# A change to a kernel

A Trainium2 kernel in raw Bass. Each change is traced through the code before it is run; then its result is given, and at the end why.

## The inputs

From the reference program:

~~~python
D_MODEL = 2048
BATCH = 1
SEQ = 256
DEPTH = 1
HEAD_DIM = 64
D_MIX = D_MODEL
N_MIX_HEADS = D_MIX // HEAD_DIM
N_CONV_GROUPS = N_MIX_HEADS // 4
N_FOX_HEADS = (N_MIX_HEADS - N_CONV_GROUPS) // 2
N_NSA_HEADS = N_MIX_HEADS - N_CONV_GROUPS - N_FOX_HEADS
NSA_GROUP = 4
N_NSA_KV = N_NSA_HEADS // NSA_GROUP
D_FOX = N_FOX_HEADS * HEAD_DIM
D_NSA = N_NSA_HEADS * HEAD_DIM
D_NSA_KV = N_NSA_KV * HEAD_DIM
D_CONV = N_CONV_GROUPS * HEAD_DIM
IN_SPLITS = (D_FOX, D_FOX, D_FOX, N_FOX_HEADS,
             D_NSA, D_NSA_KV, D_NSA_KV, D_NSA_KV, D_NSA_KV, D_NSA_KV, D_NSA_KV, 3 * N_NSA_HEADS,
             D_CONV, D_CONV)
D_IN = sum(IN_SPLITS)
D_FF = 4 * D_MODEL
Q_BLOCK = 128
CMP_LEN = 32
CMP_STRIDE = 16
SEL_LEN = 64
N_SEL = 16
WINDOW = 512
CONV_WIDTH = 31
N_BUCKETS = 32
MAX_DISTANCE = 128
EPS = 1e-6
NEG = -1e30
BIG = 1e9
kernel_name = "hybrid_fox_nsa_conformer_adaln_trunk"
_drawn_inputs = setup_inputs
def setup_inputs(seed: int = 0) -> dict:
    key = jax.random.key(seed)
    ks = jax.random.split(key, 24)
    n = jax.random.normal
    f32 = jnp.float32
    L, Dh = CMP_LEN, HEAD_DIM
    return {
        "x": n(ks[0], (BATCH, SEQ, D_MODEL), f32),
        "c": n(ks[1], (BATCH, D_MODEL), f32),
        "w_mod": n(ks[2], (DEPTH, D_MODEL, 6 * D_MODEL), f32) * (0.5 * D_MODEL ** -0.5),
        "b_mod": n(ks[3], (DEPTH, 6 * D_MODEL), f32) * 0.02,
        "norm1_g": 1.0 + 0.05 * n(ks[4], (DEPTH, D_MODEL), f32),
        "w_in": n(ks[5], (DEPTH, D_MODEL, D_IN), f32) * D_MODEL ** -0.5,
        "b_f": jax.random.uniform(ks[6], (DEPTH, N_FOX_HEADS), f32, 3.0, 6.0),
        "w_cmp_k": n(ks[7], (DEPTH, L, Dh, Dh), f32) * (L * Dh) ** -0.5,
        "w_cmp_v": n(ks[8], (DEPTH, L, Dh, Dh), f32) * (L * Dh) ** -0.5,
        "pos_cmp": n(ks[9], (DEPTH, L, Dh), f32) * 0.5,
        "conv_w": n(ks[10], (DEPTH, CONV_WIDTH, D_CONV), f32) * CONV_WIDTH ** -0.5,
        "conv_b": n(ks[11], (DEPTH, D_CONV), f32) * 0.02,
        "conv_ln_g": 1.0 + 0.05 * n(ks[12], (DEPTH, D_CONV), f32),
        "conv_ln_b": n(ks[13], (DEPTH, D_CONV), f32) * 0.02,
        "w_out": n(ks[14], (DEPTH, D_MIX, D_MODEL), f32) * D_MIX ** -0.5,
        "norm2_g": 1.0 + 0.05 * n(ks[15], (DEPTH, D_MODEL), f32),
        "w_mlp1": n(ks[16], (DEPTH, D_MODEL, D_FF), f32) * D_MODEL ** -0.5,
        "w_mlp2": n(ks[17], (DEPTH, D_FF, D_MODEL), f32) * D_FF ** -0.5,
        "rel_bias": n(ks[18], (N_BUCKETS, N_NSA_HEADS), f32) * 0.5,
        "final_g": 1.0 + 0.05 * n(ks[19], (D_MODEL,), f32),
    }
def setup_inputs(seed=0):
    import zlib
    import numpy as np
    out = dict(_drawn_inputs(seed))
    spreads = {}
    factors = {'norm1_g': 6.885,
     'b_f': 4.004,
     'conv_b': 29.718,
     'conv_ln_g': 24.863,
     'conv_ln_b': 62.929,
     'rel_bias': 2.702,
     'norm2_g': 4.973,
     'pos_cmp': 3.029}
    for name, (base, spread) in spreads.items():
        noise = np.random.default_rng([zlib.crc32(name.encode()), seed]).standard_normal(out[name].shape)
        drawn = base * np.exp(spread * noise) if base else spread * noise
        out[name] = __import__('jax').numpy.asarray(drawn.astype(out[name].dtype))
    for name, factor in factors.items():
        out[name] = (out[name] * factor).astype(out[name].dtype)
    return out
~~~

## The kernel

This version passes the check below. Parts that the changes do not touch are left out, as marked.

~~~python
import math
from contextlib import ExitStack
import numpy as np
import concourse.bass as bass
from concourse import mybir
P = 128
D = 2048
S = 256
TT = S // P
KT = D // P
FF = 4 * D
HD = 64
NFOX = 12
NNSA = 12
NKV = 3
NCMP = 15
NCMP0 = 7
CMP_STRIDE = 16
CMP_LEN = 32
# ... lines 20 to 22 left out
GW = 512
TAIL = 176
# ... lines 25 to 29 left out
N_IN = 11
G_OUT = N_IN
G_MLP = G_OUT + 4
N_GROUPS = G_MLP + 8 * QUARTERS
VCOLS = 2 * GW + TAIL
COL_F = 1152
# ... lines 36 to 41 left out
MOD_HEADS = [0, 1, 2, 3, 4, 5, 6, 7] + list(range(16, 36, 2))
MOD_OUT = [2, 2, 2, 0]
# ... lines 44 to 46 left out
def view(ap, dims, shift=0):
    return bass.AP(ap.tensor, ap.offset + shift, [list(ap.ap[0])] + [list(d) for d in dims])
def build(nc, x_d, c_d, wmod_d, bmod_d, n1_d, n2_d, fg_d, main_d, tail_d, bf_d, wck_d, wcv_d, pos_d,
# ... lines 50 to 52 left out
    bias_scratch = nc.dram_tensor("bias_scratch", (NNSA, BPAD), f32, kind="Internal").ap()
    ctx = ExitStack()
    with ctx:
        def sb(name, shape, dt=f32, where=ctx):
# ... lines 57 to 63 stand in the diff
        acc = [sb(f"acc{i}", [P, D]) for i in range(2)]
        ident = sb("ident", [P, P])
        ones = sb("ones", [P, P])
        ones_conv = sb("ones_conv", [P, P])
        tri = sb("tri", [P, P])
        causal = sb("causal", [P, S])
# ... lines 70 to 92 left out
        region = ExitStack()
        act_hi = sb("act_hi", [P, KT, S], f32r, region)
        act_lo = sb("act_lo", [P, KT, S], f32r, region)
        region.close()
        region = ExitStack()
        bias_t = sb("bias_t", [P, NNSA, S], f32, region)
# ... lines 99 to 104 stand in the diff
        x_a = sb("x_a", [P, TT, D], f32, phase)
        xn_t = sb("xn_t", [P, KT, S], f32, phase)
        onehot = sb("onehot", [NB, S], f32, phase)
        bias_p = sb("bias_p", [NNSA, BPAD], f32, phase)
        h_f = [sb(f"h_f{i}", [P, 2 * S], f32, phase) for i in range(2)]
        sq_a = sb("sq_a", [P, D], f32, phase)
        phase.close()
        phase = ExitStack()
        z_t = sb("z_t", [P, 24, S], f32, phase)
        val = sb("val", [P, TT, VCOLS], f32, phase)
        conv_in = sb("conv_in", [P, CT, CONV_W - 1 + S], f32, phase)
# ... lines 116 to 122 stand in the diff
        row_sum = sb("row_sum", [P, 72], f32, phase)
        row_r = sb("row_r", [P, 72], f32, phase)
        log_f = sb("log_f", [P, TT, NFOX], f32, phase)
        lf = [sb(f"lf{i}", [P, TT, NFOX], f32, phase) for i in range(5)]
        gate = sb("gate", [P, TT, 3 * NNSA], f32, phase)
# ... lines 128 to 136 stand in the diff
        phase = ExitStack()
        x2 = sb("x2", [P, TT, D], f32, phase)
        upd = sb("upd", [P, TT * GW], f32, phase)
        y = sb("y", [P, TT, D], f32, phase)
        late = ExitStack()
# ... lines 142 to 146 left out
        relu = sb("relu", [P, 4 * S], f32, phase)
        phase.close()
        y_out = [raw[i] for i in range(4)]
        p_cmp_t = z_t[:, 18:21, :]
# ... lines 151 to 156 stand in the diff
        t_bank = [pair[1][:, 0:GW], pair[1][:, GW:2 * GW]]
        o_bank = [pair[0][:, 0:GW], pair[0][:, GW:2 * GW]]
        small_in = sem("small_in")
        x_in = sem("x_in")
# ... lines 161 to 164 left out
        lo_done = sem("lo_done")
        pe_half = sem("pe_half")
        evac_act = sem("evac_act")
# ... lines 168 to 208 left out
        s_ready = sem("s_ready")
        s_biased = sem("s_biased")
        p_ready = sem("p_ready")
        t_ready = sem("t_ready")
        t_act = sem("t_act")
        t_dve = sem("t_dve")
# ... lines 215 to 224 stand in the diff
        h_hi = sem("h_hi")
        relu_ok = sem("relu_ok")
        u_step = sem("u_step")
        x2_in = sem("x2_in")
        x2_sum = sem("x2_sum")
        fg_in = sem("fg_in")
        y_gain = sem("y_gain")
        y_ok = sem("y_ok")
        y_out_s = sem("y_out_s")
# ... lines 234 to 239 stand in the diff
            def weights(g, q, source=None):
                if isinstance(g, int) and g == 0:
                    sp.wait_ge(mod_step, MOD_FIRST - 4 + q + 2)
                else:
                    sp.wait_ge(lo_done, (g - 1) * 8 + 2 * q + 2)
                if source is None:
                    sp.dma_start(raw[q][:, :], main_d[g * 4 + q, :, :]).then_inc(raw_full[q], 16)
                else:
                    sp.dma_start(raw[q][:, 0:4 * TAIL], source).then_inc(raw_full[q], 16)
            def modulation(m, slot):
                if not (isinstance(m, int) and m < MOD_FIRST + 2):
                    sp.wait_ge(mod_step, m)
                sp.dma_start(mod_raw[slot][:, :], wmod_d[m, :, :]).then_inc(mod_full[slot], 16)
            for m in range(4):
                sp.dma_start(raw[m][:, :], wmod_d[m, :, :]).then_inc(raw_full[m], 16)
            def first_modulation(i):
                for r in range(4):
                    sp.wait_ge(mod_step, i * 4 + (r - 2))
                    sp.dma_start(raw[r][:, :], wmod_d[i * 4 + r, :, :]).then_inc(raw_full[r], 16)
            with sp.Fori(1, 4) as i:
                first_modulation(i)
            for tt in range(TT):
                sp.dma_start(x_a[:, tt, :], x_d[tt * P:(tt + 1) * P, :]).then_inc(x_in, 16)
# ... lines 263 to 265 left out
            for g in range(N_IN):
                for q in range(4):
                    if g == 8:
                        weights(g, q, tail_d[q, :, :])
                    else:
                        weights(g, q)
# ... lines 272 to 280 stand in the diff
            for tt in range(TT):
                sp.dma_start(x2[:, tt, :], x_d[tt * P:(tt + 1) * P, :]).then_inc(x2_in, 16)
            for i in range(1, 4):
                for q in range(4):
                    weights(G_OUT + i, q)
# ... lines 286 to 295 left out
            sp.wait_ge(pe_mod, 5)
            sp.dma_start(acc[1][:, :], fg_d.to_broadcast([P, D])).then_inc(fg_in, 16)
            with sp.Fori(1, QUARTERS) as q:
                mlp_loads(q)
            for i in range(4):
                tt, half = i // 2, i % 2
                sp.wait_ge(y_ok, i + 1)
                sp.dma_start(out_d[tt * P:(tt + 1) * P, half * D // 2:(half + 1) * D // 2],
                             y_out[i][:, 0:D // 2]).then_inc(y_out_s, 16)
            sp.wait_ge(y_out_s, 4 * 16)
        @block.gpsimd
        def _(pool):
# ... lines 308 to 314 left out
            step(nc.gpsimd.affine_select(out=ident[:, :], in_=ident[:, :], compare_op=ALU.not_equal, fill=1.0,
                                         base=0, pattern=[[-1, P]], channel_multiplier=1))
# ... lines 317 to 319 left out
            step(nc.gpsimd.affine_select(out=tri[:, :], in_=tri[:, :], compare_op=ALU.is_ge, fill=0.0,
                                         base=0, pattern=[[1, P]], channel_multiplier=-1))
            step(nc.gpsimd.memset(causal[:, :], 0.0))
            step(nc.gpsimd.affine_select(out=causal[:, :], in_=causal[:, :], compare_op=ALU.is_ge, fill=NEG,
                                         base=P, pattern=[[-1, S]], channel_multiplier=1))
# ... lines 325 to 329 left out
            step(nc.gpsimd.affine_select(out=seen[:, :], in_=seen[:, :], compare_op=ALU.is_ge, fill=0.0,
                                         base=-(CMP_LEN - 1), pattern=[[0, 1]], channel_multiplier=1))
# ... lines 332 to 343 left out
        def _(act):
            A = nc.scalar.activation
# ... lines 346 to 354 left out
            A(c_tmp[:, :], c_col[:, :], ACT.Sigmoid).then_inc(c_sig, 1)
# ... lines 356 to 362 left out
            A(root[:, :], mean_sq[:, :], ACT.Sqrt).then_inc(act_root, 1)
            act.wait_ge(rstd_ok, 1)
            for tt in range(TT):
                A(x_a[:, tt, :], x_a[:, tt, :], ACT.Copy, scale=rstd[:, tt:tt + 1]).then_inc(xn_ok, 1)
            act.wait_ge(bias_ps, 1)
            act.wait_ge(consts, 1)
            A(bias_p[:, P - 1:P - 1 + S], aux[3][0:NNSA, 0:S], ACT.Copy).then_inc(bias_row, 1)
            act.wait_ge(bias_row, 1)
            act.dma_start(bias_scratch[:, :], bias_p[:, :]).then_inc(bias_out, 16)
            for b in range(KT // 2):
                act.wait_ge(xt_ps, b + 1)
                A(xn_t[:, 2 * b:2 * b + 2, :], aux[b % 2][:, :].rearrange("p (k t) -> p k t", k=2),
                  ACT.Copy).then_inc(xt_ok, 1)
# ... lines 376 to 382 left out
            def weight_hi(g, j, width=GW, first=False):
# ... lines 384 to 386 left out
                A(w_hi[j % 4][:, 0:2 * width], block_half(raw, j, width), ACT.Copy).then_inc(hi_done, 1)
            def evacuate(g):
                act.wait_ge(pe_half, 8 * (g + 1))
                if g == 0:
                    A(conv_in[:, :, CONV_W - 1:], pair[0][:, :].rearrange("p (k t) -> p k t", k=CT),
                      ACT.Copy).then_inc(evac_act, 1)
                elif g == 1:
                    A(conv_y[:, :, :], pair[1][:, :].rearrange("p (k t) -> p k t", k=CT),
                      ACT.Sigmoid).then_inc(evac_act, 1)
                elif g < 8:
                    A(z_t[:, 4 * (g - 2):4 * (g - 1), :], pair[g % 2][:, :].rearrange("p (k t) -> p k t", k=4),
                      ACT.Copy, scale=HD ** -0.5 if g < 5 else 1.0).then_inc(evac_act, 1)
                else:
                    at, width = {8: (2 * GW, TAIL), 9: (0, GW), 10: (GW, GW)}[g]
                    A(val[:, :, at:at + width],
                      pair[g % 2][:, :].rearrange("p (t n) -> p t n", t=TT)[:, :, 0:width],
                      ACT.Copy).then_inc(evac_act, 1)
            act.wait_ge(bias_out, 16)
            for g in range(N_IN):
                for j in range(HALVES):
# ... lines 407 to 409 left out
                    if g == 9 and j == 5:
                        act.wait_ge(evac_act, 9)
# ... lines 412 to 414 left out
                        A(lf[1][:, :, :], lf[1][:, :, :], ACT.Exp, scale=-1.0).then_inc(lf_exp, 1)
            evacuate(N_IN - 1)
            act.wait_ge(pe_half, 8 * N_IN)
            act.wait_ge(bias_out, 16)
            diag = bass.AP(bias_scratch.tensor, bias_scratch.offset, [[1, P], [BPAD, NNSA], [1, S]])
            act.dma_start(bias_t[:, :, :], diag).then_inc(bias_in, 16)
# ... lines 421 to 433 stand in the diff
                    A(root_b, var_b, ACT.Sqrt).then_inc(ln_root, 1)
                else:
                    act.wait_ge(ln_y, 1)
                    A(conv_in[:, :, 0:S], conv_y[:, :, :], ACT.Sigmoid).then_inc(ln_sig, 1)
            def attend(a):
                if a < 36:
                    sign = 1.0 if a < NFOX else -1.0
                    act.wait_ge(s_biased, a + 1)
                    A(score[a % 3][:, 0:P], score[a % 3][:, 0:P], ACT.Exp, scale=sign,
                      bias=neg_max[:, 2 * a:2 * a + 1], accum_out=row_sum[:, 2 * a:2 * a + 1])
# ... lines 444 to 456 stand in the diff
                if a == 8:
                    conv_norm(1)
                if a == 26:
                    act.wait_ge(cmp_x, 2)
                    A(p_cmp[:, :, :, 0:16], s_cmp[:, :, :, :], ACT.Exp).then_inc(cmp_exp, 1)
            for b in range(8):
                if b < 6:
                    act.wait_ge(mt_ps, b + 1)
                    A(act_hi[:, 2 * b:2 * b + 2, :], aux[b % 2][:, :].rearrange("p (k t) -> p k t", k=2),
                      ACT.Copy).then_inc(mt_hi, 1)
                else:
                    if b == 6:
                        act.wait_ge(mt_ps, 6)
                    A(act_hi[:, 2 * b:2 * b + 2, :], conv_y[:, 2 * (b - 6):2 * (b - 6) + 2, :],
                      ACT.Copy).then_inc(mt_hi, 1)
# ... lines 472 to 484 left out
            A(root[:, :], mean_sq[:, :], ACT.Sqrt).then_inc(act_root, 1)
# ... lines 486 to 493 left out
            def mlp_quarter(q, first=False, final=False):
                for i in range(8):
                    g = q * 8 + (G_MLP + i)
                    for j in range(HALVES):
                        if j == 4 and 1 <= i <= 4:
# ... lines 499 to 501 left out
                            A(relu[:, :], pair[i % 2][:, :], ACT.Relu).then_inc(evac_act, 1)
# ... lines 503 to 516 left out
            A(root[:, :], mean_sq[:, :], ACT.Sqrt).then_inc(act_root, 1)
        @block.tensor
        def _(pe):
            mm = nc.tensor.matmul
            def transposed_group(g, par, ready, reach):
                for j in range(HALVES):
# ... lines 523 to 525 left out
                    for kk in range(2):
                        k = 2 * j + kk
                        for m in range(4):
                            out = pair[par][:, m * S:(m + 1) * S]
                            cols = slice(kk * GW + m * P, kk * GW + (m + 1) * P)
# ... lines 531 to 537 left out
            def straight_group(g, par, a_hi, a_lo, ready, reach, width=GW):
                for j in range(HALVES):
                    if ready is not None:
                        pe.wait_ge(ready, reach(j))
                    pe.wait_ge(lo_done, g * 8 + (j + 1))
                    for kk in range(2):
                        k = 2 * j + kk
                        for tt in range(TT):
                            out = pair[par][:, tt * GW:tt * GW + width]
                            cols = slice(kk * width, (kk + 1) * width)
# ... lines 548 to 563 left out
            mm(aux[3][0:NNSA, 0:S], rel_t[:, :], onehot[:, :], start=True, stop=True).then_inc(bias_ps, 1)
# ... lines 565 to 582 left out
            with pe.Fori(1, 4) as i:
                for par in range(2):
                    pe.wait_ge(evac_act, i * 2 + (par - 1))
                    transposed_group(i * 2 + par, par, None, None)
            for g in range(8, N_IN):
                pe.wait_ge(evac_act, g - 1)
# ... lines 589 to 593 left out
            for n, base in enumerate((0, HD)):
                out = aux[1 + n][base:base + NFOX, 0:S]
                mm(out[:, 0:P], log_f[:, 0, :], tri[:, :], start=True, stop=True)
                mm(out[:, P:S], log_f[:, 0, :], ones[:, :], start=True, stop=False)
                last = mm(out[:, P:S], log_f[:, 1, :], tri[:, :], start=False, stop=True)
            last.then_inc(f_ps, 1)
# ... lines 600 to 628 stand in the diff
                        last = mm(out[:, at:at + n], pick, f_lo[base:base + NFOX, 0:n], start=False, stop=True)
                last.then_inc(s_ready, 1)
            def transposes(a):
                pe.wait_ge(p_ready, a + 1)
# ... lines 633 to 654 stand in the diff
                    for ct in range(CT):
                        last = mm(aux[3][:, 0:S], ones_conv[:, :], conv_y[:, ct, :], start=ct == 0,
                                  stop=ct == CT - 1)
                    last.then_inc(ln_ps, 1)
# ... lines 659 to 668 left out
                if a == 14:
# ... lines 670 to 678 left out
                    last.then_inc(cmp_ps, 1)
                if a == 18:
                    pe.wait_ge(cmp_sb, 2)
                    for g in range(NKV):
                        last = nc.tensor.transpose(aux[3][:, P + g * HD:P + (g + 1) * HD], v_cmp_t[:, g, :],
                                                   ident[0:HD, 0:HD])
                    last.then_inc(cmp_ps, 1)
                if a == 24:
# ... lines 687 to 698 stand in the diff
                    pe.wait_ge(cmp_exp, 1)
                    if tt:
                        pe.wait_ge(cmp_sb, 5)
                    for g in range(NKV):
                        last = nc.tensor.transpose(
                            aux[3][:, g * P:(g + 1) * P],
                            p_cmp[:, tt, 4 * g:4 * g + 4, :].rearrange("p h n -> p (h n)"), ident[:, :])
                    last.then_inc(cmp_ps, 1)
                if a < 36:
# ... lines 708 to 727 stand in the diff
                for kk in range(2):
                    for tt in range(TT):
                        k = 2 * b + kk
                        last = nc.tensor.transpose(aux[b % 2][:, kk * S + tt * P:kk * S + (tt + 1) * P],
                                                   mix[:, tt, k * P:(k + 1) * P], ident[:, :])
# ... lines 733 to 749 left out
            def mlp_up(q):
                with pe.Fori(0, 2) as i:
                    for par in range(2):
                        pe.wait_ge(evac_dve, q * 4 + (3 + par))
                        pe.wait_ge(evac_act, q * 4 + i * 2 + (N_IN - 1 + par))
                        transposed_group(q * 8 + i * 2 + (G_MLP + par), (1 + par) % 2, h2_ready, lambda j: j + 1)
            def mlp_down(q, i, par):
                pe.wait_ge(evac_act, q * 4 + (N_IN + 3 + par))
# ... lines 758 to 771 left out
        def _(dve):
            v = nc.vector
            TS, TTn, STT = v.tensor_scalar, v.tensor_tensor, v.scalar_tensor_tensor
            chain = [0]
            def link(ins):
                ins.then_inc(dve_c, 1)
                chain[0] += 1
                dve.wait_ge(dve_c, chain[0])
            def weight_lo(g, j, width=GW):
                dve.wait_ge(hi_done, g * 8 + (j + 1))
                TTn(w_lo[j % 4][:, 0:2 * width], block_half(raw, j, width),
                    w_hi[j % 4][:, 0:2 * width].bitcast(f32), ALU.subtract).then_inc(lo_done, 1)
            def modulation(m, k, section, src, full, arrivals, first=False):
# ... lines 785 to 789 left out
                STT(out, src[:, :], c_act[:, bass.ds(k, 1)], out, ALU.mult, ALU.add).then_inc(mod_step, 1)
# ... lines 791 to 821 left out
            def split_h(n, source, ready):
                for b in range(KT // 2):
                    dve.wait_ge(h_ok, KT * n + 2 * b + 2)
                    src = source[b % 2][:, :].rearrange("p (k t) -> p k t", k=2)
                    v.tensor_copy(act_hi[:, 2 * b:2 * b + 2, :], src).then_inc(h_hi, 1)
                    dve.wait_ge(h_hi, KT // 2 * n + b + 1)
                    TTn(act_lo[:, 2 * b:2 * b + 2, :], src, act_hi[:, 2 * b:2 * b + 2, :].bitcast(f32),
                        ALU.subtract).then_inc(ready, 1)
            def taps():
                dve.wait_ge(evac_act, 2)
# ... lines 832 to 850 left out
            for g in range(N_IN):
                for j in range(HALVES):
# ... lines 853 to 861 left out
                    if g == 9 and j == 4:
                        dve.wait_ge(evac_act, 9)
# ... lines 864 to 867 left out
                    if g == 10 and j == 1:
# ... lines 869 to 879 left out
                        STT(log_f[:, :, :], s, -2.0, lf[0][:, :, :], ALU.mult, ALU.add).then_inc(lf_ok, 1)
# ... lines 881 to 885 left out
            v.tensor_copy(neg_id_r[:, :], neg_id[:, :])
            for bank, base in ((aux[1], 0), (aux[2], HD)):
                part = slice(base, base + NFOX)
                link(v.tensor_copy(f_hi[part, :], bank[part, 0:S]))
# ... lines 890 to 895 stand in the diff
            def cmp_bias(parity, tt, count):
                at = S - 1 - (CMP_LEN - 1) if tt else P - 1 - (CMP_LEN - 1)
                return view(bias_t[:, parity, :], [[2 * S, NNSA // 2], [-CMP_STRIDE, count]], at)
            def compress_inputs():
                dve.wait_ge(evac_act, 8)
                for n, (dst, tokens, blocks) in enumerate(((0, 0, 16), (1, 16, 15))):
                    for odd in range(2):
                        src = z_t[odd * HD:(odd + 1) * HD, 18:21, :]
# ... lines 904 to 908 left out
            def outputs(unit):
                a = 4 * unit
                dve.wait_ge(o_ready, a + 4)
                link(v.reciprocal(row_r[:, 2 * a:2 * a + 8], row_sum[:, 2 * a:2 * a + 8]))
                if a >= NFOX:
# ... lines 914 to 918 left out
                    at = NFOX * HD + h * HD
                else:
                    at = a * HD
# ... lines 922 to 924 left out
                if a < 24:
                    TTn(out, bank, r, ALU.mult).then_inc(o_used, 1)
                else:
                    t = view(add_t[:, :], [[4 * HD, TT], [HD, 4], [1, HD]])
                    TTn(t, bank, r, ALU.mult).then_inc(o_used, 1)
# ... lines 930 to 935 stand in the diff
                    if a >= 3:
                        dve.wait_ge(t_ready, a - 2)
                    if a < NFOX:
                        for tt, (at, n) in enumerate(((0, P), (P, S))):
                            link(STT(sc[:, at:at + n], ps[:, at:at + n], f_q[:, tt, a:a + 1], causal[:, S - n:S],
# ... lines 941 to 943 left out
                    else:
                        if a == NFOX:
                            dve.wait_ge(bias_in, 16)
                        h = (a - NFOX) % NNSA
                        for tt, (at, n) in enumerate(((0, P), (P, S))):
                            last = v.tensor_tensor_reduce(
                                out=sc[:, at:at + n], in0=ps[:, at:at + n], in1=bias_of(h, tt), scale=-1.0,
                                scalar=3e38, op0=ALU.add, op1=ALU.min,
# ... lines 952 to 962 stand in the diff
                    later_modulation(m)
                    m += 1
                if a == 11:
                    dve.wait_ge(pe_mod, 4)
                    v.tensor_copy(shift2[:, :], aux[3][:, 0:KT]).then_inc(col_ok, 1)
                if a == 2:
# ... lines 969 to 971 left out
                    TTn(conv_in[:, :, 0:S], conv_y[:, :, :], conv_y[:, :, :], ALU.mult).then_inc(ln_sq, 1)
                if a == 12:
                    dve.wait_ge(pe_half, 8 * N_IN)
                    compress_inputs()
                if a == 6:
                    dve.wait_ge(ln_ps, 2)
                    TS(var_b, aux[3][:, S:2 * S], EPS, None, ALU.add).then_inc(ln_var, 1)
                if a == 7:
# ... lines 980 to 987 left out
                    for ct in range(CT):
                        last = TS(conv_y[:, ct, :], conv_y[:, ct, :], lng[:, ct:ct + 1], lnb[:, ct:ct + 1],
                                  ALU.mult, ALU.add)
                    last.then_inc(ln_y, 1)
                if a == 10:
# ... lines 993 to 1013 stand in the diff
                        bank = aux[0] if odd else aux[3]
                        for tt, count in enumerate((NCMP0, NCMP)):
                            at = (tt * NNSA + odd) * 16
                            last = TTn(view(s_cmp[:, :, :, :], [[32, NNSA // 2], [1, count]], at),
                                       view(bank[:, :], [[32, NNSA // 2], [1, count]], at),
                                       cmp_bias(odd, tt, count), ALU.add)
                    last.then_inc(cmp_sb, 1)
                    dve.wait_ge(cmp_sb, 4)
                    flat = s_cmp[:, :, :, :].rearrange("p t h n -> p (t h) n")
                    link(v.tensor_reduce(cmp_m[:, :], flat, AX.X, ALU.max))
                    TTn(flat, flat, view(cmp_m[:, :], [[1, TT * NNSA], [0, 16]]), ALU.subtract).then_inc(cmp_x, 1)
                if a == 27:
# ... lines 1026 to 1030 left out
                    link(TTn(r3, r3, view(gate[:, :, :], [[3 * NNSA, TT], [3, NNSA]]), ALU.mult))
                    link(TS(cmp_r[:, 0:NNSA], cmp_r[:, 0:NNSA], seen[:, 0:1], None, ALU.mult))
                if a in (31, 35):
                    tt = (a - 31) // 4
                    dve.wait_ge(cmp_ps, 4 + tt)
# ... lines 1036 to 1049 stand in the diff
                       else conv_y[:, 2 * (b - 6):2 * (b - 6) + 2, :])
                TTn(act_lo[:, 2 * b:2 * b + 2, :], src, act_hi[:, 2 * b:2 * b + 2, :].bitcast(f32),
                    ALU.subtract).then_inc(mix_ready, 1)
            def gated(bank3, cols, done):
# ... lines 1054 to 1056 left out
                TTn(upd3, bank3, gate3, ALU.mult).then_inc(evac_dve, 1)
            upd3 = upd[:, :].rearrange("p (t n) -> p t n", t=TT)
            bank3 = [pair[i][:, :].rearrange("p (t n) -> p t n", t=TT) for i in range(2)]
            def out_residual(i):
                dve.wait_ge(pe_half, 8 * (G_OUT + i + 1))
# ... lines 1062 to 1064 left out
                cols = slice(i * GW, (i + 1) * GW)
                gated(bank3[(1 + i) % 2], cols, i)
                dve.wait_ge(evac_dve, i + 1)
                TTn(x2[:, :, cols], x2[:, :, cols], upd3, ALU.add).then_inc(x2_sum, 1)
# ... lines 1069 to 1078 left out
            STT(scale_h[:, :], aux[2][:, KT:2 * KT], 1.0, n2[:, :], ALU.add, ALU.mult).then_inc(col_ok, 1)
            inverse_rms(1)
            dve.wait_ge(rstd_ok, 2)
            for n in range(2 * TT):
                tt, cols = n % TT, slice(n // TT * (D // 2), (n // TT + 1) * (D // 2))
                TS(xn2[:, tt, cols], x2[:, tt, cols], rstd[:, tt:tt + 1], None, ALU.mult).then_inc(xn_ok, 1)
            split_h(1, h2_f, h2_ready)
            def square(q, i):
                tiles = slice(4 * i, 4 * i + 4)
                r3 = relu[:, :].rearrange("p (k t) -> p k t", k=4)
                dve.wait_ge(evac_act, q * 4 + (N_IN + i + 1))
                TTn(relu[:, :], relu[:, :], relu[:, :], ALU.mult).then_inc(u_step, 1)
                dve.wait_ge(u_step, q * 8 + (2 * i + 1))
                v.tensor_copy(u_hi[:, tiles, :], r3).then_inc(u_step, 1)
                dve.wait_ge(u_step, q * 8 + (2 * i + 2))
                TTn(u_lo[:, tiles, :], r3, u_hi[:, tiles, :].bitcast(f32), ALU.subtract).then_inc(u_ready, 1)
            def down_sum(q, cg, first=False):
                cols = slice(cg * GW, (cg + 1) * GW)
                dve.wait_ge(pe_half, q * 64 + 8 * (G_MLP + 4 + cg + 1))
                if first:
                    v.tensor_copy(y[:, :, cols], bank3[(1 + cg) % 2]).then_inc(evac_dve, 1)
                else:
                    dve.wait_ge(evac_dve, q * 4 + (cg + 1))
                    TTn(y[:, :, cols], y[:, :, cols], bank3[(1 + cg) % 2], ALU.add).then_inc(evac_dve, 1)
            def gate_y():
                dve.wait_ge(gate_row, 8)
                dve.wait_ge(evac_dve, 4 + 4 * (QUARTERS - 1))
                for cg in range(4):
                    cols = slice(cg * GW, (cg + 1) * GW)
                    link(TTn(y[:, :, cols], y[:, :, cols], view(acc[0][:, cols], [[0, TT], [1, GW]]), ALU.mult))
                    TTn(x2[:, :, cols], x2[:, :, cols], y[:, :, cols], ALU.add).then_inc(x2_sum, 1)
                    yield
            def down_last(cg):
                cols = slice(cg * GW, (cg + 1) * GW)
# ... lines 1113 to 1149 left out
            for i in range(4):
                tt, cols = i // 2, slice(i % 2 * (D // 2), (i % 2 + 1) * (D // 2))
# ... lines 1152 to 1165 left out
def kernel(x, c, w_mod, b_mod, norm1_g, w_in, b_f, w_cmp_k, w_cmp_v, pos_cmp, conv_w, conv_b, conv_ln_g,
# ... lines 1167 to 1173 left out
    at = dict(zip(names, np.split(w_in, np.cumsum(sizes)[:-1], axis=1)))
# ... lines 1175 to 1218 left out
~~~

## The check

Each version is built for the chip and then run in the instruction-level simulator with its race detector on. The run must end, and the outputs must be finite and agree with the reference within bounds. A version can fail by a data race, a semaphore race, a deadlock, NaN or inf, wrong values, a read of memory that it has not written, or a refusal by the build. The simulator fills memory that was never written with NaN and refuses most reads of bytes that still belong to an earlier tile. The race detector takes semaphore waits and drains, with what follows from them, as order. Queue order serves between TensorE's matmuls and transposes, except in the row-tile case below; on another engine it does not order a compute instruction's write after an earlier compute instruction's read, whatever the distance. It also counts as data races, when nothing orders them, two engines on one PSUM bank and 32-partition quadrant, reads included; two matmuls from different row tiles of one tiling mode into one bank and quadrant; and two Pool instructions in which different Q7 cores both read or both write the same 16 partitions, the cores being counted from each operand's start partition. A wait on an engine's compute instruction covers its earlier compute instructions. Most reads of SBUF or PSUM bytes last written under another tensor's name are refused, padding included.

## Change 1, to the kernel above

~~~diff
--- before.py
+++ after.py
@@ -57,7 +57,14 @@
             return where.enter_context(nc.sbuf_tensor(name, shape, dt))
         def sem(name):
             return ctx.enter_context(nc.semaphore(name))
-        raw = [sb(f"raw{i}", [P, 4 * GW]) for i in range(4)]
+        slots = ExitStack()
+        raw = [sb(f"raw{i}", [P, 4 * GW], f32, slots) for i in (2, 3)]
+        slots.close()
+        slots = ExitStack()
+        fox_v = [sb(f"fox_v{i}", [P, TT, NFOX * HD], f32r, slots) for i in range(2)]
+        slots.close()
+        hold_raw = sb("hold_raw", [P, 2 * 4 * GW])
+        raw = [sb(f"raw{i}", [P, 4 * GW]) for i in (0, 1)] + raw
         w_hi = [sb(f"w_hi{i}", [P, 2 * GW], f32r) for i in range(4)]
         w_lo = [sb(f"w_lo{i}", [P, 2 * GW], f32r) for i in range(4)]
         mod_raw = [sb(f"mod_raw{i}", [P, D]) for i in range(2)]
@@ -99,6 +106,7 @@
         wck = sb("wck", [P, CMP_STRIDE, HD], f32, region)
         wcv = sb("wcv", [P, CMP_STRIDE, HD], f32, region)
         cmp_in = sb("cmp_in", [P, 6, S], f32, region)
+        nsa_v = [sb(f"nsa_v{i}", [P, TT, 2 * NKV * HD], f32r, region) for i in range(2)]
         region.close()
         hold = sb("hold", [P, 2 * KT * S])
         phase = ExitStack()
@@ -116,7 +124,6 @@
         conv_y = sb("conv_y", [P, CT, S], f32, phase)
         k_swap = sb("k_swap", [P, 3, S], f32, phase)
         score = [sb(f"score{i}", [P, 3 * P], f32, phase) for i in range(3)]
-        prob_t = [sb(f"prob_t{i}", [P, 3 * P], f32, phase) for i in range(2)]
         mix = sb("mix", [P, TT, NFOX * HD + NNSA * HD], f32, phase)
         add_t = sb("add_t", [P, TT * 4 * HD], f32, phase)
         neg_max = sb("neg_max", [P, 72], f32, phase)
@@ -128,9 +135,9 @@
         f_q = sb("f_q", [P, TT, NFOX], f32, phase)
         f_hi = sb("f_hi", [P, S], f32r, phase)
         f_lo = sb("f_lo", [P, S], f32r, phase)
-        k_cmp = sb("k_cmp", [P, NKV, NCMP], f32, phase)
+        k_cmp = [sb(f"k_cmp{i}", [P, NKV, 16], f32r, phase) for i in range(2)]
         v_cmp_t = sb("v_cmp_t", [HD, NKV, P], f32, phase)
-        v_cmp = sb("v_cmp", [P, NKV, HD], f32, phase)
+        v_cmp = sb("v_cmp", [P, NKV, 4 * HD], f32, phase)
         cmp_m = sb("cmp_m", [P, TT * NNSA], f32, phase)
         cmp_r = sb("cmp_r", [P, TT * NNSA], f32, phase)
         phase.close()
@@ -151,6 +158,8 @@
         p_cmp = z_t[:, 0:3, :].rearrange("p k t -> p (k t)").rearrange("p (t h n) -> p t h n", t=TT, h=NNSA)
         s_cmp = z_t[:, 3:5, :].rearrange("p k t -> p (k t)")[:, 0:TT * NNSA * 16]\
             .rearrange("p (t h n) -> p t h n", t=TT, h=NNSA)
+        qk = [w_hi, w_lo]
+        prob = [[w[3][:, n * 3 * P:(n + 1) * 3 * P] for n in range(2)] for w in (w_hi, w_lo)]
         var_b, root_b, inv_b, newton_b = (conv_in[:, i, 0:S] for i in range(4))
         pair = [ctx.enter_context(nc.psum_tensor(f"pair{i}", [P, 2 * GW], f32)) for i in range(2)]
         aux = [ctx.enter_context(nc.psum_tensor(f"aux{i}", [P, GW], f32)) for i in range(4)]
@@ -215,10 +224,15 @@
         o_ready = sem("o_ready")
         o_used = sem("o_used")
         swap_ok = sem("swap_ok")
+        qk_hi = sem("qk_hi")
+        qk_lo = sem("qk_lo")
+        v_hi = sem("v_hi")
+        v_lo = sem("v_lo")
         cmp_x = sem("cmp_x")
         cmp_ps = sem("cmp_ps")
         cmp_sb = sem("cmp_sb")
         cmp_exp = sem("cmp_exp")
+        mix_mul = sem("mix_mul")
         mix_done = sem("mix_done")
         mt_ps = sem("mt_ps")
         mt_hi = sem("mt_hi")
@@ -234,6 +248,15 @@
         N_SMALL = 12
         def block_half(tensor, j, width):
             return tensor[(j // 2) % 4][:, (j % 2) * 2 * width:(j % 2 + 1) * 2 * width]
+        def qk_pieces(b):
+            if b < 3:
+                return [(z_t[:, 2 * b:2 * b + 2, :], 0, 2), (z_t[:, 12 + 2 * b:14 + 2 * b, :], 2, 2)]
+            b -= 3
+            return [(z_t[:, 6 + 2 * b:8 + 2 * b, :], 0, 2), (z_t[:, 21 + b:22 + b, :], 2, 1),
+                    (k_swap[:, b:b + 1, :], 3, 1)]
+        def qk_slot(part, b, tile, tiles):
+            return part[b % 3][:, tile * S:(tile + tiles) * S].rearrange("p (k t) -> p k t", k=tiles)
+        QK_AT = [0, 1, 3, 6, 9, 13]
         block = ctx.enter_context(nc.Block())
         @block.sync
         def _(sp):
@@ -272,9 +295,13 @@
                     if q < MOD_IN[g]:
                         modulation(m, m % 2)
                         m += 1
-            for q in range(4):
+            for q in range(2):
                 weights(G_OUT, q)
-            for _ in range(len(MOD_HEADS) + MOD_OUT[0]):
+            for n in range(len(MOD_HEADS) + MOD_OUT[0]):
+                if n == 10:
+                    sp.wait_ge(o_ready, NFOX)
+                    for q in range(2, 4):
+                        weights(G_OUT, q)
                 modulation(m, m % 2)
                 m += 1
             sp.wait_ge(mix_ready, 8)
@@ -421,13 +448,25 @@
             for h in range(2):
                 act.dma_start(wck[h * HD:(h + 1) * HD, :, :], wck_d[h, :, :, :]).then_inc(cmp_w_in, 16)
                 act.dma_start(wcv[h * HD:(h + 1) * HD, :, :], wcv_d[h, :, :, :]).then_inc(cmp_w_in, 16)
-            act.wait_ge(evac_act, 8)
-            A(k_swap[HD:P, :, :], z_t[0:HD, 21:24, :], ACT.Copy).then_inc(swap_ok, 1)
-            A(k_swap[0:HD, :, :], z_t[HD:P, 21:24, :], ACT.Copy).then_inc(swap_ok, 1)
+            def split_qk(b):
+                if b == 3:
+                    act.wait_ge(evac_act, 8)
+                    A(k_swap[HD:P, :, :], z_t[0:HD, 21:24, :], ACT.Copy).then_inc(swap_ok, 1)
+                    A(k_swap[0:HD, :, :], z_t[HD:P, 21:24, :], ACT.Copy).then_inc(swap_ok, 1)
+                    act.wait_ge(swap_ok, 2)
+                if b >= 3:
+                    act.wait_ge(s_ready, 4 * (b - 2))
+                for src, tile, tiles in qk_pieces(b):
+                    last = A(qk_slot(w_hi, b, tile, tiles), src, ACT.Copy)
+                last.then_inc(qk_hi, 1)
+            act.wait_ge(evac_act, N_IN)
+            split_qk(0)
             for cg in range(4):
                 act.wait_ge(pe_mod, 3)
                 A(acc[0][:, cg * GW:(cg + 1) * GW], pair[cg // 2][:, (cg % 2) * GW:(cg % 2 + 1) * GW],
                   ACT.Copy).then_inc(gate_row, 1)
+            act.wait_ge(lo_done, 8 * N_IN)
+            A(fox_v[0][:, :, :], val[:, :, 0:NFOX * HD], ACT.Copy).then_inc(v_hi, 1)
             def conv_norm(part):
                 if part == 0:
                     act.wait_ge(ln_var, 1)
@@ -444,13 +483,17 @@
                     A(score[a % 3][:, P:3 * P], score[a % 3][:, P:3 * P], ACT.Exp, scale=sign,
                       bias=neg_max[:, 2 * a + 1:2 * a + 2], accum_out=row_sum[:, 2 * a + 1:2 * a + 2])\
                         .then_inc(p_ready, 1)
+            for a in range(36 + 2):
+                if a in QK_AT and a:
+                    split_qk(QK_AT.index(a))
+                if a == 8:
+                    A(nsa_v[0][:, :, :], val[:, :, NFOX * HD:COL_F], ACT.Copy).then_inc(v_hi, 1)
                 b = a - 2
-                if 0 <= b < 36 and b % 2 == 0:
+                if b >= 0:
                     act.wait_ge(t_ready, b + 1)
                     if b >= 2:
                         act.wait_ge(o_ready, b - 1)
-                    A(prob_t[0][:, :], t_bank[0][:, 0:3 * P], ACT.Copy).then_inc(t_act, 1)
-            for a in range(36 + 2):
+                    A(prob[0][b % 2], t_bank[b % 2][:, 0:3 * P], ACT.Copy).then_inc(t_act, 1)
                 attend(a)
                 if a == 4:
                     conv_norm(0)
@@ -600,29 +643,33 @@
             pe.wait_ge(evac_act, N_IN)
             rows(0, [pair[cg // 2][:, (cg % 2) * GW:(cg % 2 + 1) * GW] for cg in range(4)])
             pe.wait_ge(f_sb, 2)
-            def key_of(a, base):
-                if a < NFOX:
-                    return z_t[base:base + HD, 12 + a // 2, :]
-                n = (a - NFOX) // NNSA * NKV + (a - NFOX) % NNSA // 4
-                if n % 2 == a % 2:
-                    return z_t[base:base + HD, 21 + n // 2, :]
-                return k_swap[base:base + HD, n // 2, :]
+            def split_product(out, left, right, stop=True):
+                mm(out, left[0], right[0], start=True, stop=False)
+                mm(out, left[0], right[1], start=False, stop=False)
+                return mm(out, left[1], right[0], start=False, stop=stop)
+            def qk_tile(b, tile, base, cols):
+                return [part[b % 3][base:base + HD, tile * S + cols.start:tile * S + cols.stop] for part in qk]
             def scores(a):
                 base = HD * (a % 2)
                 out = aux[a % 3]
-                query = z_t[base:base + HD, a // 2 if a < NFOX else 6 + (a - NFOX) % NNSA // 2, :]
-                key = key_of(a, base)
-                if a == 0:
-                    pe.wait_ge(evac_act, 8)
+                if a < NFOX:
+                    query = key = a // 4
+                    at_q, at_k = a // 2 % 2, 2 + a // 2 % 2
+                else:
+                    h = (a - NFOX) % NNSA
+                    n = (a - NFOX) // NNSA * NKV + h // 4
+                    query, key = 3 + h // 4, 3 + n // 2
+                    at_q, at_k = h // 2 % 2, 2 if n % 2 == a % 2 else 3
+                if a % 4 == 0 and a < 24:
+                    pe.wait_ge(qk_lo, a // 4 + 1)
                 if a >= 3:
                     pe.wait_ge(s_biased, a - 2)
-                if a == NFOX:
-                    pe.wait_ge(swap_ok, 2)
                 if a == 24:
                     pe.wait_ge(cmp_sb, 4)
                 for tt, (at, n) in enumerate(((0, P), (P, S))):
-                    last = mm(out[:, at:at + n], query[:, tt * P:(tt + 1) * P], key[:, 0:n], start=True,
-                              stop=a >= NFOX)
+                    last = split_product(out[:, at:at + n],
+                                         qk_tile(query, at_q, base, slice(tt * P, (tt + 1) * P)),
+                                         qk_tile(key, at_k, base, slice(0, n)), stop=a >= NFOX)
                     if a < NFOX:
                         pick = neg_id_r[base:base + NFOX, a:a + 1].to_broadcast([NFOX, P])
                         mm(out[:, at:at + n], pick, f_hi[base:base + NFOX, 0:n], start=False, stop=False)
@@ -633,22 +680,28 @@
                 if a == 0:
                     pe.wait_ge(gate_row, 4)
                 if a >= 2:
-                    pe.wait_ge(t_dve if a % 2 else t_act, a // 2)
+                    pe.wait_ge(t_dve, a - 1)
                 for n in range(3):
                     last = nc.tensor.transpose(t_bank[a % 2][:, n * P:(n + 1) * P],
                                                score[a % 3][:, n * P:(n + 1) * P], ident[:, :])
                 last.then_inc(t_ready, 1)
             def outputs(a):
-                pe.wait_ge(t_dve if a % 2 else t_act, a // 2 + 1)
+                pe.wait_ge(t_dve, a + 1)
                 unit, r = a // 4, a % 4
+                if a in (0, NFOX):
+                    pe.wait_ge(v_lo, 1 + a // NFOX)
                 if r == 0 and unit >= 2:
                     pe.wait_ge(o_used, unit - 1)
-                at = a * HD if a < NFOX else NFOX * HD + ((a - NFOX) // NNSA * NKV + (a - NFOX) % NNSA // 4) * HD
+                at = a * HD if a < NFOX else ((a - NFOX) // NNSA * NKV + (a - NFOX) % NNSA // 4) * HD
+                values = fox_v if a < NFOX else nsa_v
                 out = [o_bank[unit % 2][:, (tt * 4 + r) * HD:(tt * 4 + r + 1) * HD] for tt in range(TT)]
-                pt = prob_t[a % 2]
-                mm(out[0], pt[:, 0:P], val[:, 0, at:at + HD], start=True, stop=True)
-                mm(out[1], pt[:, P:2 * P], val[:, 0, at:at + HD], start=True, stop=False)
-                mm(out[1], pt[:, 2 * P:3 * P], val[:, 1, at:at + HD], start=False, stop=True).then_inc(o_ready, 1)
+                p_t = [[part[a % 2][:, n * P:(n + 1) * P] for part in prob] for n in range(3)]
+                v_t = [[part[:, tt, at:at + HD] for part in values] for tt in range(TT)]
+                split_product(out[0], p_t[0], v_t[0])
+                split_product(out[1], p_t[1], v_t[0], stop=False)
+                mm(out[1], p_t[2][0], v_t[1][0], start=False, stop=False)
+                mm(out[1], p_t[2][0], v_t[1][1], start=False, stop=False)
+                mm(out[1], p_t[2][1], v_t[1][0], start=False, stop=True).then_inc(o_ready, 1)
             for a in range(36 + 3):
                 if a == 2:
                     pe.wait_ge(conv_sem, CONV_STEPS)
@@ -687,12 +740,14 @@
                     pe.wait_ge(cmp_sb, 3)
                     pe.wait_ge(s_biased, 22)
                     for odd in range(2):
-                        for tt, count in enumerate((NCMP0, NCMP)):
+                        base = HD * odd
+                        for tt in range(TT):
                             for h in range(odd, NNSA, 2):
                                 at = (tt * NNSA + h) * 16
-                                last = mm((aux[0] if odd else aux[3])[:, at:at + count],
-                                          z_t[HD * odd:HD * odd + HD, 6 + h // 2, tt * P:(tt + 1) * P],
-                                          k_cmp[HD * odd:HD * odd + HD, h // 4, 0:count], start=True, stop=True)
+                                last = split_product((aux[0] if odd else aux[3])[:, at:at + 16],
+                                                     qk_tile(3 + h // 4, h // 2 % 2, base,
+                                                             slice(tt * P, (tt + 1) * P)),
+                                                     [part[base:base + HD, h // 4, :] for part in k_cmp])
                     last.then_inc(cmp_ps, 1)
                 if a in (30, 34):
                     tt = (a - 30) // 4
@@ -708,20 +763,18 @@
                     scores(a)
                 if 0 <= a - 2 < 36:
                     transposes(a - 2)
+                if a == 37:
+                    pe.wait_ge(cmp_sb, 6)
+                    pe.wait_ge(s_biased, 36)
+                    for tt in range(TT):
+                        for g in range(NKV):
+                            n = tt * NKV + g
+                            last = mm(aux[n // 2][:, n % 2 * S:(n % 2 + 1) * S],
+                                      view(p_cmp_t, [[1, P]], n * P), v_cmp[:, g, :], start=True, stop=True)
+                    last.then_inc(cmp_ps, 1)
                 if a >= 3:
                     outputs(a - 3)
-            pe.wait_ge(cmp_sb, 6)
-            pe.wait_ge(s_biased, 36)
-            for r in range(4):
-                rows_r = slice(32 * r, 32 * r + 32)
-                for tt in range(TT):
-                    for g in range(NKV):
-                        at = (tt * NKV + g) * HD
-                        last = mm(aux[r][:, at:at + HD], p_cmp_t[rows_r, :, :].rearrange("p a b -> p (a b)")
-                                  [:, (tt * NKV + g) * P:(tt * NKV + g + 1) * P],
-                                  v_cmp[rows_r, g, :], start=True, stop=True, tile_position=(32 * r, 0))
-            last.then_inc(cmp_ps, 1)
-            pe.wait_ge(mix_done, 4)
+            pe.wait_ge(mix_done, 3)
             for b in range(6):
                 if b >= 2:
                     pe.wait_ge(mix_ready, b - 1)
@@ -890,6 +943,15 @@
                 last = TTn(f_lo[part, :], bank[part, 0:S], f_hi[part, :].bitcast(f32), ALU.subtract)
             last.then_inc(f_sb, 1)
             dve.wait_ge(f_sb, 2)
+            def split_qk(b):
+                dve.wait_ge(qk_hi, b + 1)
+                for src, tile, tiles in qk_pieces(b):
+                    last = TTn(qk_slot(w_lo, b, tile, tiles), src, qk_slot(w_hi, b, tile, tiles).bitcast(f32),
+                               ALU.subtract)
+                last.then_inc(qk_lo, 1)
+            def split_v(n, value, source):
+                dve.wait_ge(v_hi, n + 1)
+                TTn(value[1], source, value[0].bitcast(f32), ALU.subtract).then_inc(v_lo, 1)
             def bias_of(h, tt):
                 n = (tt + 1) * P
                 return view(bias_t[:, h, :], [[-1, n]], n - 1)
@@ -930,6 +992,12 @@
                     dve.wait_ge(o_used, unit + 1)
                     link(TTn(out, out, t, ALU.add))
             for a in range(36 + 5):
+                if a in QK_AT:
+                    split_qk(QK_AT.index(a))
+                if a == 1:
+                    split_v(0, [part[:, :, :] for part in fox_v], val[:, :, 0:NFOX * HD])
+                if a == 8:
+                    split_v(1, [part[:, :, :] for part in nsa_v], val[:, :, NFOX * HD:COL_F])
                 if a < 36:
                     sc, ps = score[a % 3], aux[a % 3]
                     dve.wait_ge(s_ready, a + 1)
@@ -952,11 +1020,10 @@
                                 accum_out=neg_max[:, 2 * a + tt:2 * a + tt + 1])
                     last.then_inc(s_biased, 1)
                 b = a - 2
-                if 0 <= b < 36 and b % 2:
-                    dve.wait_ge(t_ready, b + 1)
-                    if b >= 3:
-                        dve.wait_ge(o_ready, b - 1)
-                    v.tensor_copy(prob_t[1][:, :], t_bank[1][:, 0:3 * P]).then_inc(t_dve, 1)
+                if 0 <= b < 36:
+                    dve.wait_ge(t_act, b + 1)
+                    TTn(prob[1][b % 2], t_bank[b % 2][:, 0:3 * P], prob[0][b % 2].bitcast(f32), ALU.subtract)\
+                        .then_inc(t_dve, 1)
                 if a >= 5 and (a - 5) % 4 == 3:
                     outputs((a - 5) // 4)
                 if a in MOD_HEADS:
@@ -993,21 +1060,32 @@
                     dve.wait_ge(ln_sig, 1)
                     link(TTn(conv_y[:, :, :], conv_y[:, :, :], conv_in[:, :, 0:S], ALU.mult))
                 if a == 15:
+                    v.memset(v_cmp[:, :, :], 0.0)
+                    for part in k_cmp:
+                        v.tensor_copy(part[:, :, NCMP:16], causal[:, 0:NKV].rearrange("p (g n) -> p g n", n=1))
                     link(v.memset(v_cmp_t[:, :, :], 0.0))
                     link(v.memset(s_cmp[:, :, :, :], NEG))
                     link(v.memset(p_cmp[:, :, :, 16:32], 0.0))
                     dve.wait_ge(cmp_ps, 1)
                     kc = aux[3][0:HD, 0:NKV * NCMP].rearrange("p (g n) -> p g n", g=NKV)
-                    v.tensor_copy(k_cmp[0:HD, :, :], kc)
-                    v.tensor_copy(k_cmp[HD:P, :, :], kc).then_inc(cmp_sb, 1)
+                    for half in (slice(0, HD), slice(HD, P)):
+                        last = v.tensor_copy(k_cmp[0][half, :, 0:NCMP], kc)
+                    link(last)
+                    for half in (slice(0, HD), slice(HD, P)):
+                        last = TTn(k_cmp[1][half, :, 0:NCMP], kc, k_cmp[0][half, :, 0:NCMP].bitcast(f32),
+                                   ALU.subtract)
+                    last.then_inc(cmp_sb, 1)
                     for g in range(NKV):
                         last = v.tensor_copy(view(v_cmp_t[:, g, :], [[32, 4], [1, NCMP]]),
                                              view(aux[3][0:HD, :], [[0, 4], [1, NCMP]], HD + g * NCMP))
                     last.then_inc(cmp_sb, 1)
                 if a == 19:
                     dve.wait_ge(cmp_ps, 2)
-                    v.tensor_copy(v_cmp[:, :, :], aux[3][:, P:P + NKV * HD].rearrange("p (g d) -> p g d", g=NKV))\
-                        .then_inc(cmp_sb, 1)
+                    for r in range(4):
+                        rows_r = slice(32 * r, 32 * r + 32)
+                        last = v.tensor_copy(v_cmp[rows_r, :, r * HD:(r + 1) * HD],
+                                             aux[3][rows_r, P:P + NKV * HD].rearrange("p (g d) -> p g d", g=NKV))
+                    last.then_inc(cmp_sb, 1)
                 if a == 23:
                     dve.wait_ge(cmp_ps, 3)
                     for odd in range(2):
@@ -1036,14 +1114,18 @@
                     v.tensor_copy(view(p_cmp_t, [[1, NKV * P]], tt * NKV * P), aux[3][:, 0:NKV * P])\
                         .then_inc(cmp_sb, 1)
             dve.wait_ge(cmp_ps, 6)
-            for r in range(4):
-                gated = view(cmp_r[:, :], [[NNSA, TT], [4, NKV], [0, HD]], r)
-                t = view(add_t[:, :], [[NKV * HD, TT], [HD, NKV], [1, HD]])
-                out = view(mix[:, :, :], [[(NFOX + NNSA) * HD, TT], [4 * HD, NKV], [1, HD]],
-                           NFOX * HD + r * HD)
-                link(TTn(t, view(aux[r][:, :], [[NKV * HD, TT], [HD, NKV], [1, HD]]), gated, ALU.mult))
-                TTn(out, out, t, ALU.add).then_inc(mix_done, 1)
-                dve.wait_ge(mix_done, r + 1)
+            for n in range(3):
+                units = [divmod(2 * n + i, NKV) for i in range(2)]
+                for i, (tt, g) in enumerate(units):
+                    TTn(view(add_t[:, :], [[HD, 4], [1, HD]], i * S),
+                        view(aux[n][:, :], [[HD, 4], [1, HD]], i * S),
+                        view(cmp_r[:, :], [[1, 4], [0, HD]], tt * NNSA + 4 * g), ALU.mult).then_inc(mix_mul, 1)
+                dve.wait_ge(mix_mul, 2 * n + 2)
+                for i, (tt, g) in enumerate(units):
+                    out = mix[:, tt, NFOX * HD + g * 4 * HD:NFOX * HD + (g + 1) * 4 * HD]
+                    last = TTn(out, out, add_t[:, i * S:(i + 1) * S], ALU.add)
+                last.then_inc(mix_done, 1)
+                dve.wait_ge(mix_done, n + 1)
             for b in range(8):
                 dve.wait_ge(mt_hi, b + 1)
                 src = (aux[b % 2][:, :].rearrange("p (k t) -> p k t", k=2) if b < 6
~~~

### Trace

1. Hunks in order.
 - Allocation: `raw[2]`, `raw[3]` share bytes with `fox_v[0..1]`; `hold_raw` keeps the span; `nsa_v` joins `region`.
 - Phase tensors: `prob_t` goes, `k_cmp` becomes two f32r parts of 16 columns, `v_cmp` widens to 4*HD.
 - Names: `qk = [w_hi, w_lo]`; `prob` sits in `w_hi[3]` and `w_lo[3]`.
 - Semaphores: `qk_hi`, `qk_lo`, `v_hi`, `v_lo`, `mix_mul`. Helpers: `qk_pieces`, `qk_slot`, `QK_AT = [0, 1, 3, 6, 9, 13]`.
 - SP: G_OUT blocks 2 and 3 wait for `o_ready` 12.
 - ACT: `split_qk`, the `fox_v[0]` and `nsa_v[0]` copies, and an evacuation of `t_bank` for every head with `t_act`.
 - PE: three-term products; `t_dve` counted per head; the compressed output moves to a=37, without row tiles.
 - DVE: `split_qk`, `split_v`, a low part of every probability after `t_act`; compression fills; new final sums.

2. Space. `raw[2..3]` is 2*8192 = 16384 B, `fox_v` 2*6144 = 12288 B, `hold_raw` 16384 B, so the span is unchanged. `region` is 12288 + 4096 + 4096 + 6144 + 6144 = 32768 B, exactly `hold` (2*16*256*4 = 32768). The phase changes by -3072 + (384 - 180) + (3072 - 768) = -564 B. Space closes.

3. Can `fox_v` meet live `raw` bytes? ACT writes it after `act.wait_ge(lo_done, 8 * N_IN)`. Each `lo_done` follows a `hi_done`, so both readers of the last `raw` blocks are finished. The reload waits for `sp.wait_ge(o_ready, NFOX)`, that is, `outputs(11)`, the last Fox reader. Closed by that wait. The load behind n=10 is for head 20 by `MOD_HEADS`, whereas `outputs(11)` comes at PE a=14, so that wait does not itself close a loop.

4. Are the `w_hi` bytes free for `split_qk(0)`? `act.wait_ge(pe_half, 8 * N_IN)` stands before it, and PE waited for `lo_done` before reading the weights, so PE and DVE reads are finished. Slots are b%3. At b=3 slot 0 is reused after `s_ready` 4, so heads 0 to 3 are read; b=4 waits for 8 and b=5 for 12. DVE's write of the low slot follows `qk_hi`, hence the same wait. Memory order closes.

5. Shapes and numbers. For b=0 the pieces are z_t 0:2 and 12:14, tiles 0,1 and 2,3. Head 3 uses block 0, `at_q = 1`, `at_k = 3`, which is z_t[1] and z_t[13]; this agrees with the old `a // 2` and `12 + a // 2`. For a=12, h=0, n=0, query block 3, tile 0 is z_t[6] and key tile 2 is z_t[21]. Each operand pair is f32r on both sides. Values close here.

6. The probability path, first trips. ACT at iteration a takes b=a-2: `act.wait_ge(t_ready, b + 1)`, then `A(prob[0][b % 2], ...).then_inc(t_act, 1)`, before `attend(a)`. So `t_act` reaches 1 at ACT a=2, 2 at a=3, 3 at a=4, 4 at a=5. DVE at iteration a waits `dve.wait_ge(t_act, b + 1)`: 1 at a=2, 2 at a=3, 3 at a=4, 4 at a=5. Old DVE waited only for `t_ready` on odd b. DVE now depends on ACT having entered the same iteration. Does anything in ACT wait for a later DVE iteration?

7. ACT after `attend(4)`: `if a == 4: conv_norm(0)`, whose part 0 begins `act.wait_ge(ln_var, 1)`. The printed producer is in DVE: `if a == 6: dve.wait_ge(ln_ps, 2)` then `TS(var_b, ...).then_inc(ln_var, 1)`. So ACT cannot leave iteration 4 until DVE is inside iteration 6.

8. DVE iteration 5 by hand: no split (5 is not in `QK_AT`); `s_ready` 6, which PE can give (`scores(5)` needs `s_biased` 3 and `qk_lo` 2); the bias operations increment `s_biased` to 6; then b=3 and `dve.wait_ge(t_act, 4)`. `t_act` stands at 3, because its fourth increment is ACT iteration 5, b=3, after `conv_norm(0)`. DVE waits for ACT, ACT waits for `ln_var`, and `ln_var` needs DVE iteration 6. That is a cycle.

9. Is there a way round? `t_act` is incremented only in that ACT line, once per head; in iteration 4 it has been given for b=0,1,2, total 3. Could `ln_var` come from an earlier DVE place? The printed increment is the a==6 one, with the `ln_ps` 2 wait that needs the squares of a==2; a second increment in an omitted line would contradict a threshold of 1 for a single root. Both waits stand in queues processed in order: the Trainium skill says ScalarE and VectorE queues are strict FIFO, so neither engine can pass its wait.

10. Even without the `t_act` wait the cycle remains. At DVE a=6 the top of the body runs `split_qk(3)`, which waits `qk_hi` 4; ACT gives the fourth at its a=6 iteration, again after `conv_norm(0)`. The `ln_var` increment comes later in the same DVE body. This is a second, independent cycle over the same pair.

11. Why the old order ran, as a test of the reading. Old DVE at a=5 needed `t_ready` 4, which PE gives from `p_ready` 4 (ACT `attend(3)`) and `t_dve` 1, and `o_ready` 2. At a=6, b=4 was even, so DVE took nothing from `t_bank`. `s_ready` 7 needed `s_biased` 4 only. PE's `outputs(2)` needed `t_act` 2, given by ACT a=4 before `attend(4)`. DVE thus reached `ln_var` with ACT parked in `conv_norm(0)`. The old count resolves, so the finding is not an artefact.

12. Earlier trips, for a fault met before this. ACT and DVE read one `t_bank` in turn by `t_act`; PE reuses the bank after `t_dve` a-1, which covers both reads. `prob[0][b % 2]` is rewritten after `o_ready` b-1, the output of head b-2. `fox_v` low is waited for by `v_lo` 1. At DVE a=0 and a=1, `qk_hi` 1 and 2 come from ACT before its loop and at its a=1; ACT `attend(0)` needs `s_biased` 1 from DVE a=0. No cycle or race is found before a=4.

13. Remaining places, briefly. The a=15 fill of `k_cmp` column 15 comes from `causal`, written long before. The a==15 `s_cmp` memset over z_t 3:5 follows DVE's own `split_qk` reads through `qk_lo`, PE, `s_ready`. `v_cmp` is zeroed over all columns before the block copies, making a 128-row product equal to four 32-row ones. The a=37 product writes `aux[0..2]` after `s_biased` 36. None of these is reached.

14. Weighing. The one certain fault is the ACT/DVE cycle: ACT in iteration 4 on `ln_var`, DVE in iteration 5 on `t_act` 4. It holds on every schedule, since all of its edges are semaphore waits in two in-order queues. The forecast is a hang in the attention loop; a build refusal or an earlier race stays a small remainder.

Verdict before the run: it deadlocks (chance of passing: 3 in 100).

### Result

The version deadlocked.

~~~text
DeadlockException: Deadlock detected!
simulate(): machine quiescent with 43 timeline(s) still parked — deadlock:
  core 0 I-1309: parked on SemWait { wait: SyncWait { sync_type: semaphore, id: 151, ant_name: Some("ln_var"), wait_mode: sem_ge_imm, wait_value: Some(1), wait_reg: None }, receive_overhead_ns: 8 }
  core 0 I-297: parked on SemWait { wait: SyncWait { sync_type: semaphore, id: 114, ant_name: Some("mod_step"), wait_mode: sem_ge_imm, wait_value: Some(63), wait_reg: None }, receive_overhead_ns: 0 }
  core 0 I-3913: parked on SemWait { wait: SyncWait { sync_type: semaphore, id: 164, ant_name: Some("t_dve"), wait_mode: sem_ge_imm, wait_value: Some(4), wait_reg: None }, receive_overhead_ns: 29 }
~~~

## Trying a fix

Steps 7, 8 and 10 found it: `ln_var` 1 is ACT in `conv_norm(0)`, and `t_dve` 4 is PE in `outputs(3)`, behind DVE's `t_act` 4. Part 0 belongs after `attend(6)`. Part 1 moves to 9, as its `ln_y` likely comes from DVE iterations 7 to 9.

~~~diff
--- before.py
+++ after.py
@@ -496,7 +496,7 @@
                     A(prob[0][b % 2], t_bank[b % 2][:, 0:3 * P], ACT.Copy).then_inc(t_act, 1)
                 attend(a)
-                if a == 4:
+                if a == 6:
                     conv_norm(0)
-                if a == 8:
+                if a == 9:
                     conv_norm(1)
                 if a == 26:
~~~

Before ACT waits for `ln_var` it has given `qk_hi` 4 and `t_act` 5, all that DVE iteration 6 takes from it. `ln_root` then precedes `t_act` 6, and `ln_sig` follows `attend(9)`, before DVE needs it at 10. The later compression waits resolve by the same count. The risk is an unprinted line of the layer norm, or a race or wrong value in the parts of the change that have not yet run. Chance of passing: 80 in 100.

The patched version passed the check.

The run confirms that the loop now ends with right values; the patched version was not run on a chip. The move to `if a == 6` cures the cycle and keeps the whole change. The second move, to 9, rests on a guess at left-out lines about `ln_y`. It is not shown to be needed.

## Why change 1 failed

A blocking wait in ACT's loop may stand only where every ACT increment that DVE needs on the way to releasing it has been given. For `ln_var` that place is after the copy of iteration 6.

In the original kernel DVE's odd heads read `t_bank` after `t_ready` and `o_ready`, with no wait on a later ACT iteration, so `conv_norm(0)` at a==4 was harmless.

The rule comes from the code's waits and the in-order queues of ACT and DVE. A chip would therefore hang too (not run).

The trace in hindsight. The deciding step is 8, and its count holds.

Step 6 is false in "Old DVE waited only for `t_ready` on odd b": for b >= 3 it also waited `dve.wait_ge(o_ready, b - 1)`, as step 11 itself says. Step 11 is false in "given by ACT a=4 before `attend(4)`": the old copy stood at the end of `attend`, after `p_ready`, though still ahead of `conv_norm(0)`.

Step 9 argued by guess that no omitted line increments `ln_var` earlier; the parked `ln_var` wait settles that.

Step 10's second cycle, over `qk_hi` 4, is absent from the patched version: `split_qk(3)` precedes `conv_norm(0)` within iteration 6.

To carry over. When a change makes one engine wait on another inside a loop, list each blocking wait already placed in the producer's loop, and check that its release does not lie in a consumer trip later than the producer's increments so far allow.
